# A change to a kernel

A Trainium2 kernel in Tile. Each change is traced through the code before it is run; then its result is given, and at the end why.

## The inputs

From the reference program:

~~~python
D_MODEL = 1024
BATCH = 1
SEQ = 256
DEPTH = 2
CHUNK = 64
Q_BLOCK = 128
N_BRANCH = 3
BRANCH_W = D_MODEL
EPS = 1e-6
FOX_HD = 64
FOX_HEADS = BRANCH_W // FOX_HD
SSM_HD = 64
SSM_HEADS = BRANCH_W // SSM_HD
SSM_W = SSM_HEADS * SSM_HD
SSM_GROUPS = 4
SSM_STATE = 128
SSM_CONV_K = 4
SSM_CONV_DIM = SSM_W + 2 * SSM_GROUPS * SSM_STATE
DIFF_HD = 64
DIFF_HEADS = BRANCH_W // (2 * DIFF_HD)
DIFF_QK_W = DIFF_HEADS * 2 * DIFF_HD
DIFF_V_W = DIFF_HEADS * 2 * DIFF_HD
ROPE_THETA = 500000.0
ROT_DIM = DIFF_HD // 4
SPLIT_SIZES = (
    BRANCH_W, BRANCH_W, BRANCH_W, FOX_HEADS, BRANCH_W,
    SSM_W, SSM_CONV_DIM, SSM_HEADS,
    DIFF_QK_W, DIFF_QK_W, DIFF_V_W, DIFF_V_W,
    N_BRANCH * D_MODEL,
)
N_IN = sum(SPLIT_SIZES)
kernel_name = 'hybrid_fox_ssd_diffattn_streaming'
_drawn_inputs = setup_inputs
def setup_inputs(seed: int = 0) -> dict:
    key = jax.random.key(seed)
    ks = jax.random.split(key, 16)
    f32 = jnp.float32
    x = jax.random.normal(ks[0], (BATCH, SEQ, D_MODEL), f32)
    norm_w = 1.0 + 0.02 * jax.random.normal(ks[1], (DEPTH, D_MODEL), f32)
    w_in = jax.random.normal(ks[2], (DEPTH, D_MODEL, N_IN), f32) * D_MODEL ** -0.5
    b_forget = jax.random.uniform(ks[3], (DEPTH, FOX_HEADS), f32, minval=1.0, maxval=4.0)
    conv_w = jax.random.normal(ks[4], (DEPTH, SSM_CONV_K, SSM_CONV_DIM), f32) * SSM_CONV_K ** -0.5
    conv_b = 0.01 * jax.random.normal(ks[5], (DEPTH, SSM_CONV_DIM), f32)
    dt0 = jnp.exp(jax.random.uniform(ks[6], (DEPTH, SSM_HEADS), f32,
                                     minval=math.log(1e-3), maxval=math.log(1e-1)))
    dt_bias = dt0 + jnp.log(-jnp.expm1(-dt0))
    a_log = jnp.log(jax.random.uniform(ks[7], (DEPTH, SSM_HEADS), f32, minval=1.0, maxval=16.0))
    d_skip = 1.0 + 0.02 * jax.random.normal(ks[8], (DEPTH, SSM_HEADS), f32)
    ssm_norm_w = 1.0 + 0.02 * jax.random.normal(ks[9], (DEPTH, SSM_W), f32)
    diff_lambda = 0.1 * jax.random.normal(ks[10], (DEPTH, 4, DIFF_HD), f32)
    subln_w = 1.0 + 0.02 * jax.random.normal(ks[11], (DEPTH, 2 * DIFF_HD), f32)
    w_branch = jax.random.normal(ks[12], (DEPTH, N_BRANCH, BRANCH_W, D_MODEL), f32) * BRANCH_W ** -0.5
    w_out = jax.random.normal(ks[13], (DEPTH, D_MODEL, D_MODEL), f32) * D_MODEL ** -0.5
    final_norm_w = 1.0 + 0.02 * jax.random.normal(ks[14], (D_MODEL,), f32)
    return {'x': x, 'norm_w': norm_w, 'w_in': w_in, 'b_forget': b_forget, 'conv_w': conv_w,
            'conv_b': conv_b, 'dt_bias': dt_bias, 'a_log': a_log, 'd_skip': d_skip,
            'ssm_norm_w': ssm_norm_w, 'diff_lambda': diff_lambda, 'subln_w': subln_w,
            'w_branch': w_branch, 'w_out': w_out, 'final_norm_w': final_norm_w}
def setup_inputs(seed=0):
    import zlib
    import numpy as np
    out = dict(_drawn_inputs(seed))
    spreads = {}
    factors = {'conv_b': 5.626,
     'd_skip': 6.725,
     'ssm_norm_w': 4.139,
     'diff_lambda': 4.025,
     'subln_w': 8.0,
     'final_norm_w': 2.873}
    for name, (base, spread) in spreads.items():
        noise = np.random.default_rng([zlib.crc32(name.encode()), seed]).standard_normal(out[name].shape)
        drawn = base * np.exp(spread * noise) if base else spread * noise
        out[name] = jnp.asarray(drawn.astype(out[name].dtype))
    for name, factor in factors.items():
        out[name] = (out[name] * factor).astype(out[name].dtype)
    return out
~~~

## The kernel

This version passes the check below.

~~~python
import math
from contextlib import ExitStack
import numpy as np
import concourse.bass as bass
import concourse.tile as tile
from concourse import mybir
from concourse.masks import make_identity
from concourse._compat import with_exitstack
F32 = mybir.dt.float32
F32R = mybir.dt.float32r
AF = mybir.ActivationFunctionType
ALU = mybir.AluOpType
AX = mybir.AxisListType
P = 128
D = 1024
T = 256
DEPTH = 2
EPS = 1e-6
NEG = -1.0e30
BIG = 3.0e38
KT = D // P
UNITS = 4
KU = KT // UNITS
FQ, FK, FV, FF, FG = 0, 1024, 2048, 3072, 3088
SZ, SX, SB, SC, SDT = 4112, 5136, 6160, 6672, 7184
DQ, DK, DV, DG, MG = 7200, 8224, 9248, 10272, 11296
BUDGET = 3.0
URGENT = 3000
WARM = 24
BEHIND = 1
ACTSQ = (2, 4)
def rope_tables():
    pos = np.arange(T, dtype=np.float32)
    inv = np.float32(500000.0) ** (-np.arange(0, 16, 2, dtype=np.float32) / np.float32(16))
    ang = (pos[:, None] * inv[None, :]).astype(np.float32)
    c, s = np.cos(ang).T, np.sin(ang).T
    cos = np.tile(np.concatenate([c, c]), (8, 1))
    sin = np.tile(np.concatenate([-s, s]), (8, 1))
    return np.ascontiguousarray(np.stack([cos, sin], axis=1).astype(np.float32))
def chunk_list():
    names = []
    names += [("fv0", [("w", FV, 512)]), ("fv1", [("w", FV + 512, 272)]),
              ("fv2", [("w", FV + 784, 240), ("w", FF, 16), ("w", SDT, 16)])]
    col = dict(fq0=FQ, fk0=FK, fg0=FG, fq1=FQ + 512, fk1=FK + 512, fg1=FG + 512,
               sB=SB, sC=SC, sx0=SX, sx1=SX + 512, sz0=SZ, sz1=SZ + 512,
               dq0=DQ, dk0=DK, dv0=DV, dv1=DV + 512, dq1=DQ + 512, dk1=DK + 512, dg0=DG, dg1=DG + 512)
    col.update({f"mg{n}{c}": MG + n * D + 512 * c for n in range(3) for c in range(2)})
    order = ["fq0", "fk0", "fg0", "fq1", "fk1", "fg1", "sB", "sC", "sx0", "sx1", "mg00", "mg01", "wb00", "wb01",
             "sz0", "sz1", "dq0", "dk0", "dv0", "dv1", "dq1", "dk1", "dg0", "dg1",
             "mg10", "mg11", "wb10", "wb11", "mg20", "mg21", "wb20", "wb21", "wo0", "wo1"]
    for k in order:
        if k in col:
            names.append((k, [("w", col[k], 512)]))
        elif k[:2] == "wb":
            names.append((k, [("b" + k[2], 512 * int(k[3]), 512)]))
        else:
            names.append((k, [("o", 512 * int(k[2]), 512)]))
    out, off = [], 0
    for l in range(DEPTH):
        for k, parts in names:
            n = sum(p[2] for p in parts)
            out.append((l, k, parts, off, n))
            off += D * n
    return out, off
def pack_weights(w_in, w_branch, w_out):
    chunks, total = chunk_list()
    flat = np.empty(total, w_in.dtype)
    for l, k, parts, off, n in chunks:
        src = []
        for t, c, m in parts:
            a = w_in[l] if t == "w" else w_out[l] if t == "o" else w_branch[l, int(t[1])]
            src.append(a[:, c:c + m])
        a = np.concatenate(src, axis=1) if len(src) > 1 else src[0]
        flat[off:off + D * n] = a.reshape(UNITS, KU, P, n).transpose(0, 2, 1, 3).reshape(-1)
    return flat
def pack_small(conv_w, conv_b, ssm_norm_w, subln_w):
    rows = np.concatenate([conv_w.reshape(DEPTH, 64, P), conv_b.reshape(DEPTH, 16, P),
                           ssm_norm_w.reshape(DEPTH, 8, P), subln_w.reshape(DEPTH, 1, P)], axis=1)
    return np.ascontiguousarray(rows.transpose(0, 2, 1))
@with_exitstack
def trunk(ctx: ExitStack, tc: tile.TileContext, x, norm_w, weights, small, vectors,
          final_norm_w, rope_t, out):
    nc = tc.nc
    V, S, G, PE = nc.vector, nc.scalar, nc.gpsimd, nc.tensor
    const = ctx.enter_context(tc.tile_pool(name="const", bufs=1))
    wraw = ctx.enter_context(tc.tile_pool(name="wraw", bufs=4))
    wsp = ctx.enter_context(tc.tile_pool(name="wsp", bufs=8))
    ap = ctx.enter_context(tc.tile_pool(name="ap", bufs=20))
    sp = ctx.enter_context(tc.tile_pool(name="sp", bufs=5))
    tp = ctx.enter_context(tc.tile_pool(name="tp", bufs=2))
    sm = ctx.enter_context(tc.tile_pool(name="sm", bufs=2))
    dr = ctx.enter_context(tc.tile_pool(name="dr", bufs=1, space=bass.MemoryType.DRAM))
    pp = ctx.enter_context(tc.tile_pool(name="pp", bufs=3, space=bass.MemoryType.PSUM))
    pq = ctx.enter_context(tc.tile_pool(name="pq", bufs=3, space=bass.MemoryType.PSUM))
    pt = ctx.enter_context(tc.tile_pool(name="pt", bufs=2, space=bass.MemoryType.PSUM))
    SMALL = nc.sync
    def a4(shape=None):
        return ap.tile(shape or [P, 4, 256], F32, name="a4")
    def halves():
        return tuple([ap.tile([P, 4, 256], F32R, name="a4") for _ in range(2)] for _ in range(2))
    def at(half, kt):
        return half[kt // 4][:, kt % 4, :]
    def bank(pool, name):
        return pool.tile([P, 512], F32, name=name)
    ident = const.tile([P, P], F32, name="ident")
    upper = const.tile([P, P], F32, name="upper")
    ones = const.tile([P, P], F32, name="ones")
    bmask = const.tile([P, 384], F32, name="bmask")
    mhalf = const.tile([P, 8], F32, name="mhalf")
    rot = const.tile([P, 2, T], F32, name="rot")
    def constants():
        make_identity(nc, ident)
        G.memset(ones, 1.0)
        G.memset(upper, 1.0)
        G.affine_select(out=upper, in_=upper, pattern=[[1, P]], compare_op=ALU.is_ge,
                        fill=0.0, base=0, channel_multiplier=-1)
        G.memset(bmask, 0.0)
        G.memset(bmask[0:64, 64:P], NEG)
        G.memset(bmask[0:64, 320:384], NEG)
        G.memset(mhalf, -0.5)
    par = [dict() for _ in range(DEPTH)]
    def load_params(l):
        d = par[l]
        lam_init = 0.8 - 0.6 * math.exp(-0.3 * l)
        pT = const.tile([P, 89], F32, name=f"pT{l}")
        nc.sync.dma_start(pT, small[l])
        br = const.tile([P, 320], F32, name=f"br{l}")
        nc.sync.dma_start(br, vectors[l].partition_broadcast(P))
        V.tensor_scalar(out=pT[:, 0:80], in0=pT[:, 0:80], scalar1=0.5, scalar2=None, op0=ALU.mult)
        V.tensor_scalar(out=pT[:, 88:89], in0=pT[:, 88:89], scalar1=0.5 * (1.0 - lam_init),
                        scalar2=None, op0=ALU.mult)
        d["conv"] = lambda j, k: pT[:, k * 16 + j:k * 16 + j + 1]
        d["convb"] = lambda j: pT[:, 64 + j:65 + j]
        d["snw"] = lambda j: pT[:, 80 + j:81 + j]
        d["subln"] = pT[:, 88:89]
        d["bias"] = br[:, 0:32]
        S.activation(out=br[:, 32:48], in_=br[:, 32:48], func=AF.Exp)
        d["ea"] = br[:, 32:48]
        d["dskip"] = br[:, 48:64]
        lv = br[:, 64:320].rearrange("p (a d) -> p a d", d=64)
        ls = const.tile([P, 2], F32, name=f"ls{l}")
        V.tensor_tensor(out=lv[:, 0::2, :], in0=lv[:, 0::2, :], in1=lv[:, 1::2, :], op=ALU.mult)
        V.tensor_reduce(out=ls, in_=lv[:, 0::2, :], axis=AX.X, op=ALU.add)
        S.activation(out=ls, in_=ls, func=AF.Exp)
        nlam = const.tile([P, 1], F32, name=f"nlam{l}")
        V.tensor_tensor(out=nlam, in0=ls[:, 1:2], in1=ls[:, 0:1], op=ALU.subtract)
        V.tensor_scalar(out=nlam, in0=nlam, scalar1=-lam_init, scalar2=None, op0=ALU.add)
        d["nlam"] = nlam
    def rstd_of(ss, n, eps, width):
        r = sm.tile([P, 8], F32, name="rstd")
        V.tensor_scalar(out=r[:, 0:width], in0=ss, scalar1=1.0 / n, scalar2=eps,
                        op0=ALU.mult, op1=ALU.add)
        G.tensor_tensor(out=r[:, 0:width], in0=r[:, 0:width], in1=mhalf[:, 0:width], op=ALU.pow)
        return r
    def split_bank(ps, hi, lo, scale=None):
        if scale is None:
            return (S.copy(out=hi, in_=ps),
                    V.tensor_tensor(out=lo, in0=ps, in1=hi.bitcast(F32), op=ALU.subtract))
        else:
            S.activation(out=hi, in_=ps, func=AF.Copy, scale=scale)
            V.scalar_tensor_tensor(out=lo, in0=ps, scalar=scale, in1=hi.bitcast(F32),
                                   op0=ALU.mult, op1=ALU.subtract)
    def split_rows(src, hi, lo, tt, c):
        ps = bank(pt, "pt")
        for j in range(4):
            PE.transpose(ps[:, j * P:(j + 1) * P],
                         src[:, (4 * c + j) * P:(4 * c + j + 1) * P], ident)
        ts = slice(tt * P, (tt + 1) * P)
        return split_bank(ps.rearrange("p (j t) -> p j t", t=P), hi[c][:, :, ts], lo[c][:, :, ts])
    def norm_scale(ss):
        V.tensor_reduce(out=ss[:, 0:1], in_=ss, axis=AX.X, op=ALU.add)
        return rstd_of(ss[:, 0:1], D, EPS, 1)
    def norm_apply(xt, xs, r, wb, c):
        cs = slice(512 * c, 512 * c + 512)
        V.scalar_tensor_tensor(out=xs[:, cs], in0=xt[:, cs], scalar=r[:, 0:1], in1=wb[:, cs],
                               op0=ALU.mult, op1=ALU.mult)
    chunks, _ = chunk_list()
    def load_chunk(off, total, after=None, behind=()):
        units = []
        for u in range(UNITS):
            raw = wraw.tile([P, KU * 512], F32, name="raw")[:, 0:KU * total]
            o = off + u * KU * P * total
            ins = nc.sync.dma_start(raw, weights[o:o + KU * P * total].rearrange("(p f) -> p f", p=P)).ins
            if u == BEHIND:
                for late in behind:
                    tc.add_manual_dep(late, ins.name, mybir.DependencyInfo(
                        mybir.DependencyClass.NoSync, mybir.DependencyReason.DATA), reason="order")
            hi = wsp.tile([P, KU * 512], F32R, name="whi")[:, 0:KU * total]
            lo = wsp.tile([P, KU * 512], F32R, name="wlo")[:, 0:KU * total]
            with ExitStack() as es:
                if u > 0 and after:
                    for ins in after:
                        es.enter_context(tc.issue_after(ins))
                S.copy(out=hi, in_=raw)
                V.tensor_tensor(out=lo, in0=raw, in1=hi.bitcast(F32), op=ALU.subtract)
            units.append(tuple(t.rearrange("p (k n) -> p k n", k=KU) for t in (hi, lo)))
        return units, total
    ORDER = [(u, k, i) for u in range(UNITS) for k in range(KU) for i in range(3)]
    EARLY = [(u, k, i) for u, i in ((0, 0), (0, 1), (0, 2), (1, 0), (1, 2), (1, 1),
                                    (2, 0), (2, 2), (2, 1), (3, 0), (3, 2), (3, 1)) for k in range(KU)]
    def bform(ch, act, tt, order=ORDER):
        units, n = ch
        ahi, alo = act
        ps = bank(pp, "pp")
        for u, k, i in order:
            whi, wlo = units[u]
            kt = u * KU + k
            ts = slice(tt * P, (tt + 1) * P)
            a, w = ((ahi, whi), (ahi, wlo), (alo, whi))[i]
            PE.matmul(ps[:, 0:n], lhsT=at(a, kt)[:, ts], rhs=w[:, k, 0:n],
                      start=((u, k, i) == order[0]), stop=((u, k, i) == order[-1]))
        return ps
    def aform(ch, act, jj):
        units, n = ch
        ahi, alo = act
        ps = bank(pp, "pp")
        for u in range(UNITS):
            whi, wlo = units[u]
            for k in range(KU):
                kt = u * KU + k
                for j in range(2):
                    c0 = (2 * jj + j) * P
                    for i, (w, a) in enumerate(((whi, ahi), (whi, alo), (wlo, ahi))):
                        PE.matmul(ps[:, j * T:(j + 1) * T], lhsT=w[:, k, c0:c0 + P], rhs=at(a, kt),
                                  start=(kt == 0 and j == 0 and i == 0), stop=(kt == KT - 1 and j == 1 and i == 2))
        return ps
    scr_x = dr.tile([2, P, D], F32, name="scr_x")
    L = [dict() for _ in range(DEPTH)]
    def make_h(l, tt, xt, xs, ss, gap):
        st = L[l]
        if tt == 0:
            st["hT"] = halves()
        with tc.high_priority(URGENT):
            r = norm_scale(ss)
            for c in range(2):
                norm_apply(xt, xs, r, st["nwb"], c)
        yield gap
        with tc.high_priority(URGENT):
            for c in range(2):
                st["split"] = split_rows(xs, st["hT"][0], st["hT"][1], tt, c)
        st[f"h{tt}"] = True
    def load_nwb(l):
        wb = a4([P, D])
        nc.sync.dma_start(wb, norm_w[l].partition_broadcast(P))
        L[l]["nwb"] = wb
    jobs = []
    slot = [0]
    def start_job(gen, *args):
        jobs.append([gen(*args), slot[0]])
    def pump(budget):
        slot[0] += 1
        i = 0
        while i < len(jobs):
            gen, ready = jobs[i]
            if ready > slot[0]:
                i += 1
                continue
            if budget <= 0 and not (len(jobs[i]) > 2):
                i += 1
                continue
            try:
                r = next(gen)
            except StopIteration:
                jobs.pop(i)
                continue
            if r == "wait":
                pass
            else:
                gap, cost = r if isinstance(r, tuple) else (r, 0.0)
                jobs[i][1] = slot[0] + gap
                budget -= cost
            i += 1
        return budget
    def need(l, *names):
        while any(k not in L[l] for k in names):
            yield "wait"
    def small_chain(l, ps_by_tt):
        st, pr = L[l], par[l]
        v = sm.tile([P, 2, 32], F32, name="sc_v", bufs=1)
        for tt in range(2):
            V.tensor_tensor(out=v[:, tt, :], in0=ps_by_tt[tt], in1=pr["bias"], op=ALU.add)
        V.tensor_scalar(out=v[:, :, 0:16], in0=v[:, :, 0:16], scalar1=-1.0, scalar2=None, op0=ALU.mult)
        m = sm.tile([P, 2, 32], F32, name="sc_m", bufs=1)
        V.scalar_tensor_tensor(out=m, in0=v, scalar=-1.0, in1=v, op0=ALU.mult, op1=ALU.min)
        S.activation(out=m, in_=m, func=AF.Exp)
        s = sm.tile([P, 2, 32], F32, name="sc_s", bufs=1)
        V.tensor_scalar(out=s, in0=m, scalar1=2.0, scalar2=None, op0=ALU.add)
        V.reciprocal(out=s, in_=s)
        V.tensor_tensor(out=s, in0=s, in1=m, op=ALU.mult)
        q = sm.tile([P, 2, 32], F32, name="sc_q", bufs=1)
        V.tensor_tensor(out=q, in0=s, in1=s, op=ALU.mult)
        p = sm.tile([P, 2, 32], F32, name="sc_p", bufs=1)
        V.tensor_scalar(out=p, in0=q, scalar1=2.0 / 15, scalar2=None, op0=ALU.mult)
        for c in (13, 11, 9, 7, 5, 3):
            V.scalar_tensor_tensor(out=p, in0=p, scalar=2.0 / c, in1=q, op0=ALU.add, op1=ALU.mult)
        V.scalar_tensor_tensor(out=p, in0=p, scalar=2.0, in1=s, op0=ALU.add, op1=ALU.mult)
        lm = sm.tile([P, 2, 32], F32, name="sc_l")
        V.scalar_tensor_tensor(out=lm, in0=v, scalar=0.0, in1=p, op0=ALU.max, op1=ALU.add)
        dt = sm.tile([P, 2, 16], F32, name="sc_dt")
        V.tensor_copy(dt, lm[:, :, 16:32])
        for tt in range(2):
            V.scalar_tensor_tensor(out=lm[:, tt, 16:32], in0=lm[:, tt, 16:32], scalar=-1.0,
                                   in1=pr["ea"], op0=ALU.mult, op1=ALU.mult)
        yield 2, 1.5
        ps = bank(pq, "pq")
        for tt in range(2):
            PE.matmul(ps[:, tt * 16:(tt + 1) * 16], lhsT=upper, rhs=lm[:, tt, 16:32],
                      start=True, stop=True)
        acs = sm.tile([P, 2, 16], F32, name="sc_acs")
        V.tensor_copy(acs, ps[:, 0:32].rearrange("p (t h) -> p t h", h=16))
        pf = bank(pq, "pq")
        PE.matmul(pf[0:32, 0:P], lhsT=lm[:, 0, :], rhs=upper, start=True, stop=True)
        PE.matmul(pf[0:32, P:T], lhsT=lm[:, 1, :], rhs=upper, start=True, stop=False)
        PE.matmul(pf[0:16, P:T], lhsT=lm[:, 0, 0:16], rhs=ones, start=False, stop=True)
        cum = sm.tile([32, T], F32, name="sc_cum", bufs=1)
        V.tensor_copy(cum, pf[0:32, 0:T])
        V.tensor_scalar(out=cum[0:16], in0=cum[0:16], scalar1=8.0, scalar2=None, op0=ALU.mult)
        scr = dr.tile([32, T], F32, name=f"scr{l}")
        SMALL.dma_start(scr, cum)
        st.update(dt=dt, acs=acs, scr=scr)
    SPANS = ((0, slice(0, P)), (1, slice(P, 384)))
    LOH, HIH = slice(0, 64), slice(64, P)
    def stack_q(src, dst):
        for q, main, rest in zip(dst, (LOH, HIH), (HIH, LOH)):
            S.copy(out=q[main], in_=src[main])
            V.tensor_tensor(out=q[rest], in0=src[main], in1=q[main].bitcast(F32), op=ALU.subtract)
    def stack_k(src, dst, klo):
        khi = tp.tile([P, 2, T], F32R, name="khi", bufs=1)
        S.copy(out=khi, in_=src)
        for k, main, rest in zip(dst, (LOH, HIH), (HIH, LOH)):
            S.copy(out=k[main], in_=src[main])
            S.copy(out=k[rest], in_=src[main])
        V.tensor_tensor(out=klo, in0=src, in1=khi.bitcast(F32), op=ALU.subtract)
    def split_qk(key, src, tiles, jj):
        d = [t[:, 2 * jj:2 * jj + 2, :] for t in tiles]
        if key[1] == "q":
            stack_q(src, d)
        else:
            stack_k(src, d[0:2], d[2])
    def f4():
        return ap.tile([P, 4, 256], F32R, name="a4")
    def scores(st, pre, c, j, i, sc, bias, nm, rs):
        q, k, kl = st[f"{pre}q{c}"][i], st[f"{pre}k{c}"][i], st[f"{pre}k{c}"][2]
        r = HIH if i else LOH
        ps = bank(pq, "pq")
        for o, qs, n in ((0, slice(0, P), P), (P, slice(P, T), T)):
            PE.matmul(ps[:, o:o + n], lhsT=q[:, j, qs], rhs=k[:, j, 0:n], start=True, stop=False)
            PE.matmul(ps[:, o:o + n], lhsT=q[r, j, qs], rhs=kl[r, j, 0:n], start=False, stop=True)
        for t, sl in SPANS:
            V.tensor_tensor_reduce(out=sc[:, sl], in0=ps[:, sl], in1=bias[:, sl], scale=-0.125, scalar=BIG,
                                   op0=ALU.add, op1=ALU.min, accum_out=nm[:, t:t + 1])
        for t, sl in SPANS:
            S.activation(out=sc[:, sl], in_=sc[:, sl], func=AF.Exp, scale=-1.0,
                         bias=nm[:, t:t + 1], accum_out=rs[:, t:t + 1])
    def fox(l):
        st = L[l]
        yhi, ylo = halves()
        st["_yA"] = [(yhi, ylo), 0]
        for b in range(8):
            start_job(fox_pair, l, b, yhi, ylo)
    def fox_pair(l, b, yhi, ylo):
        st = L[l]
        c, j = b // 4, b % 4
        yield from need(l, "scr")
        sc = sp.tile([P, 2, 384], F32, name="sc")
        rows = st["scr"][2 * b:2 * b + 2, :]
        SMALL.dma_start(sc[:, :, 0:P], rows[:, 0:P].partition_broadcast(P))
        SMALL.dma_start(sc[:, :, P:384], rows.partition_broadcast(P))
        for i in (0, 2):
            v = sc[:, :, i * P:(i + 1) * P]
            G.affine_select(out=v, in_=v, pattern=[[0, 2], [-1, P]], compare_op=ALU.is_ge,
                            fill=NEG, base=0, channel_multiplier=1)
        yield 1, 0.0
        yield from need(l, f"fq{c}", f"fk{c}")
        nm = sm.tile([P, 2, 2], F32, name="nm")
        rs = sm.tile([P, 2, 2], F32, name="rs")
        for i in range(2):
            scores(st, "f", c, j, i, sc[:, i, :], sc[:, i, :], nm[:, i, :], rs[:, i, :])
        ri = sm.tile([P, 2, 2], F32, name="ri")
        V.reciprocal(out=ri, in_=rs)
        V.tensor_scalar(out=ri, in0=ri, scalar1=0.5, scalar2=None, op0=ALU.mult)
        for i in range(2):
            for t, sl in SPANS:
                V.tensor_scalar(out=sc[:, i, sl], in0=sc[:, i, sl], scalar1=ri[:, i, t:t + 1],
                                scalar2=None, op0=ALU.mult)
        yield 2, 2.2
        yield from need(l, "fv", f"fg{c}")
        pTs = []
        for i in range(2):
            ps = bank(pq, "pq")
            for t in range(3):
                PE.transpose(ps[:, t * P:(t + 1) * P], sc[:, i, t * P:(t + 1) * P], ident)
            pT = tp.tile([P, 384], F32, name="pT", bufs=3)
            S.copy(out=pT, in_=ps[:, 0:384])
            pTs.append(pT)
        yield 1, 0.0
        po = bank(pt, "pt")
        for i in range(2):
            h = 2 * b + i
            r = slice(64 * i, 64 * i + 64)
            v0, v1 = st["fv"]
            PE.matmul(po[r, 0:T], lhsT=v0[:, h * 64:(h + 1) * 64], rhs=pTs[i][:, 0:T],
                      start=True, stop=False)
            PE.matmul(po[r, P:T], lhsT=v1[:, h * 64:(h + 1) * 64], rhs=pTs[i][:, T:384],
                      start=False, stop=True)
        yt = sc[:, 0, 0:T]
        V.tensor_tensor(out=yt, in0=po[:, 0:T], in1=st[f"fg{c}"][:, j, :], op=ALU.mult)
        S.copy(out=at(yhi, b), in_=yt)
        V.tensor_tensor(out=at(ylo, b), in0=yt, in1=at(yhi, b).bitcast(F32), op=ALU.subtract)
        st["_yA"][1] += 1
        if st["_yA"][1] == 8:
            st["yA"] = st["_yA"][0]
        yield 1, 0.75
    def conv_tile(l, u, xc, j):
        pr = par[l]
        S.activation(out=xc, in_=u, func=AF.Identity, scale=pr["conv"](j, 3), bias=pr["convb"](j))
        for k in (2, 1, 0):
            s = 3 - k
            V.scalar_tensor_tensor(out=xc[:, s:T], in0=u[:, 0:T - s], scalar=pr["conv"](j, k),
                                   in1=xc[:, s:T], op0=ALU.mult, op1=ALU.add)
    def ssd(l):
        st = L[l]
        st["_s"] = dict(n=0)
        start_job(ssd_cb, l)
        for c in range(2):
            for tt in range(2):
                start_job(ssd_x, l, c, tt)
        for g in range(4):
            start_job(ssd_group, l, g)
        for tt in range(2):
            start_job(ssd_norm, l, tt)
    def ssd_cb(l):
        st = L[l]
        yield from need(l, "sB", "sC")
        yield 1
        bT, cT = st["sB"], st["sC"]
        cb = []
        for gp in range(2):
            ps = bank(pq, "pq")
            for i in range(2):
                for b in range(2):
                    o = (2 * i + b) * P
                    PE.matmul(ps[:, o:o + P], lhsT=bT[:, 2 * gp + i, b * P:(b + 1) * P],
                              rhs=cT[:, 2 * gp + i, b * P:(b + 1) * P], start=True, stop=True)
            m = sm.tile([P, 4, P], F32, name="cb")
            V.tensor_tensor(out=m, in0=ps.rearrange("p (a b) -> p a b", b=P),
                            in1=upper.unsqueeze(1).broadcast_to([P, 4, P]), op=ALU.mult)
            cb.append(m)
        ps = bank(pt, "pt")
        for g in range(4):
            PE.transpose(ps[:, g * P:(g + 1) * P], bT[:, g, 0:P], ident)
        btok = sm.tile([P, 512], F32, name="btok", bufs=1)
        S.copy(out=btok, in_=ps)
        e1 = sm.tile([P, 16], F32, name="e1")
        S.activation(out=e1, in_=st["acs"][:, 1, :], func=AF.Exp)
        st.update(cb=cb, btok=btok, e1=e1)
        yield 1, 1.2
    def ssd_x(l, c, tt):
        st, pr = L[l], par[l]
        yield from need(l, f"sx{c}", "dt")
        yield 1
        xc = st[f"sx{c}"]
        if c == 0:
            st[f"xdt{tt}"] = a4([P, D])
            st[f"ys{tt}"] = a4([P, D])
        xdt, y = st[f"xdt{tt}"], st[f"ys{tt}"]
        ps = bank(pt, "pt")
        for j in range(4):
            PE.transpose(ps[:, j * P:(j + 1) * P], xc[:, j, tt * P:(tt + 1) * P], ident)
        p3 = ps.rearrange("p (h d) -> p h d", d=64)
        hs = slice(8 * c, 8 * c + 8)
        o3 = lambda t: t[:, 512 * c:512 * c + 512].rearrange("p (h d) -> p h d", d=64)
        V.tensor_tensor(out=o3(xdt), in0=p3,
                        in1=st["dt"][:, tt, hs].unsqueeze(2).broadcast_to([P, 8, 64]), op=ALU.mult)
        V.tensor_tensor(out=o3(y), in0=p3,
                        in1=pr["dskip"][:, hs].unsqueeze(2).broadcast_to([P, 8, 64]), op=ALU.mult)
        st[f"x{c}{tt}"] = True
        yield 1, 1.2
    def ssd_group(l, g):
        st = L[l]
        c = g // 2
        yield from need(l, "acs", "cb", f"x{c}0", f"x{c}1")
        acs = st["acs"]
        dc = a4()
        SMALL.dma_start(dc, st["scr"][16 + 4 * g:20 + 4 * g, :].partition_broadcast(P))
        yield 1
        if g == 0:
            st["xdd"] = a4([P, D])
            st["st0"] = a4([P, D])
        xdd, st0 = st["xdd"], st["st0"]
        xdt = [st["xdt0"], st["xdt1"]]
        y = [st["ys0"], st["ys1"]]
        ds = sm.tile([P, 4], F32, name="ds")
        V.tensor_tensor(out=ds, in0=dc[:, :, P - 1], in1=acs[:, 0, 4 * g:4 * g + 4], op=ALU.subtract)
        S.activation(out=ds, in_=ds, func=AF.Exp)
        gs = slice(256 * g, 256 * g + 256)
        for i in range(4):
            for b in range(2):
                bs = slice(b * P, (b + 1) * P)
                V.tensor_scalar(out=dc[:, i, bs], in0=dc[:, i, bs],
                                scalar1=acs[:, b, 4 * g + i:4 * g + i + 1], scalar2=0.0,
                                op0=ALU.subtract, op1=ALU.min)
        S.activation(out=dc, in_=dc, func=AF.Exp)
        V.tensor_tensor(out=xdd[:, gs].rearrange("p (h d) -> p h d", d=64),
                        in0=xdt[0][:, gs].rearrange("p (h d) -> p h d", d=64),
                        in1=ds.unsqueeze(2).broadcast_to([P, 4, 64]), op=ALU.mult)
        V.tensor_tensor(out=dc, in0=dc,
                        in1=st["cb"][c][:, 2 * (g % 2):2 * (g % 2) + 2, :].rearrange("p b k -> p (b k)")
                        .unsqueeze(1).broadcast_to([P, 4, 256]), op=ALU.mult)
        yield 2, 3.2
        ps = bank(pt, "pt")
        PE.matmul(ps[:, 0:256], lhsT=st["btok"][:, g * P:(g + 1) * P], rhs=xdd[:, gs], start=True, stop=True)
        S.copy(out=st0[:, gs], in_=ps[:, 0:256])
        ps = bank(pq, "pq")
        for b in range(2):
            for i in range(4):
                h = 4 * g + i
                PE.matmul(ps[:, b * 256 + i * 64:b * 256 + (i + 1) * 64],
                          lhsT=dc[:, i, b * P:(b + 1) * P], rhs=xdt[b][:, h * 64:(h + 1) * 64],
                          start=True, stop=True)
        for b in range(2):
            V.tensor_tensor(out=y[b][:, gs], in0=y[b][:, gs], in1=ps[:, b * 256:(b + 1) * 256], op=ALU.add)
        yield 1, 0.7
        ps = bank(pq, "pq")
        PE.matmul(ps[:, 0:256], lhsT=st["sC"][:, g, P:T], rhs=st0[:, gs], start=True, stop=True)
        tmp = xdd[:, gs]
        V.tensor_tensor(out=tmp.rearrange("p (h d) -> p h d", d=64),
                        in0=ps[:, 0:256].rearrange("p (h d) -> p h d", d=64),
                        in1=st["e1"][:, 4 * g:4 * g + 4].unsqueeze(2).broadcast_to([P, 4, 64]), op=ALU.mult)
        V.tensor_tensor(out=y[1][:, gs], in0=y[1][:, gs], in1=tmp, op=ALU.add)
        st["_s"]["n"] += 1
        if st["_s"]["n"] == 4:
            st["ysd"] = True
        yield 1, 0.7
    def ssd_norm(l, tt):
        st = L[l]
        yield from need(l, "ysd", f"sz{tt}")
        y = st[f"ys{tt}"]
        V.tensor_tensor(out=y, in0=y, in1=st[f"sz{tt}"], op=ALU.mult)
        ss = sm.tile([P, 4], F32, name="ss4")
        for g in range(4):
            gs = slice(256 * g, 256 * g + 256)
            S.activation(out=st["xdt0"][:, gs], in_=y[:, gs], func=AF.Square, accum_out=ss[:, g:g + 1])
        r = rstd_of(ss, 256, 4.0 * EPS, 4)
        yield 1, 1.2
        for g in range(4):
            gs = slice(256 * g, 256 * g + 256)
            V.tensor_scalar(out=y[:, gs], in0=y[:, gs], scalar1=r[:, g:g + 1], scalar2=None, op0=ALU.mult)
        yield 1, 0.8
        if tt == 1:
            start_job(transposed, l, "yB", [st["ys0"], st["ys1"]], lambda j: par[l]["snw"](j))
    def transposed(l, name, y, scale):
        yield 1
        yhi, ylo = halves()
        for j2 in range(4):
            ps = bank(pt, "pt")
            for i in range(2):
                j = 2 * j2 + i
                for tt in range(2):
                    PE.transpose(ps[:, i * T + tt * P:i * T + (tt + 1) * P], y[tt][:, j * P:(j + 1) * P], ident)
            for i in range(2):
                j = 2 * j2 + i
                split_bank(ps[:, i * T:(i + 1) * T], at(yhi, j), at(ylo, j), scale(j))
            if j2 == 3:
                L[l][name] = (yhi, ylo)
            if j2 % 2:
                yield (1, 1.6)
    swap = [i ^ 8 for i in range(32)]
    def rope(l, c):
        st = L[l]
        q, k = st[f"_dq{c}"], st[f"_dk{c}"]
        rp = tp.tile([P, 2, T], F32, name="rp", bufs=1)
        views = []
        for hp_ in range(2):
            for t, src in enumerate((q, k)):
                for m in range(2):
                    b0 = 64 * hp_ + 32 * t + 16 * m
                    views.append((rp[b0:b0 + 16], src[64 * m:64 * m + 16, 2 * hp_:2 * hp_ + 2, :]))
        for d_, s_ in views:
            SMALL.dma_start(d_, s_)
        yield 1
        sw = tp.tile([P, 2, T], F32, name="sw")
        V.stream_shuffle(out=sw, in_=rp, mask=swap)
        V.tensor_tensor(out=sw, in0=sw, in1=rot[:, 1, :].unsqueeze(1).broadcast_to([P, 2, T]), op=ALU.mult)
        V.tensor_tensor(out=rp, in0=rp, in1=rot[:, 0, :].unsqueeze(1).broadcast_to([P, 2, T]), op=ALU.mult)
        V.tensor_tensor(out=rp, in0=rp, in1=sw, op=ALU.add)
        for d_, s_ in views:
            SMALL.dma_start(s_, d_)
        yield 1, 2.4
        for key, src in ((f"dq{c}", q), (f"dk{c}", k)):
            tiles = [f4() for _ in range(2 if key[1] == "q" else 3)]
            for jj in range(2):
                split_qk(key, src[:, 2 * jj:2 * jj + 2, :], tiles, jj)
            st[key] = tiles
            yield 1, 1.2 if key[1] == "k" else 2.4
    def diff(l):
        L[l]["_d"] = 0
        for h in range(8):
            start_job(diff_head, l, h)
    def diff_head(l, h):
        st, pr = L[l], par[l]
        c, j = h // 4, h % 4
        yield from need(l, f"dq{c}", f"dk{c}")
        sc = sp.tile([P, 2, 384], F32, name="sc")
        nm = sm.tile([P, 2, 2], F32, name="dnm")
        rs = sm.tile([P, 2, 2], F32, name="drs")
        for i in range(2):
            scores(st, "d", c, j, i, sc[:, i, :], bmask, nm[:, i, :], rs[:, i, :])
        ri = sm.tile([P, 2, 2], F32, name="dri")
        V.reciprocal(out=ri, in_=rs)
        V.tensor_scalar(out=ri[:, 1, :], in0=ri[:, 1, :], scalar1=pr["nlam"], scalar2=None, op0=ALU.mult)
        for t, sl in SPANS:
            V.tensor_scalar(out=sc[:, 1, sl], in0=sc[:, 1, sl], scalar1=ri[:, 1, t:t + 1], scalar2=None,
                            op0=ALU.mult)
            V.scalar_tensor_tensor(out=sc[:, 0, sl], in0=sc[:, 0, sl], scalar=ri[:, 0, t:t + 1],
                                   in1=sc[:, 1, sl], op0=ALU.mult, op1=ALU.add)
        yield 2, 2.3
        yield from need(l, "dv", "dg")
        if "yd0" not in st:
            st["yd0"], st["yd1"] = a4([P, D]), a4([P, D])
        ps = bank(pq, "pq")
        for t in range(3):
            PE.transpose(ps[:, t * P:(t + 1) * P], sc[:, 0, t * P:(t + 1) * P], ident)
        pT = tp.tile([P, 384], F32, name="pT", bufs=3)
        S.copy(out=pT, in_=ps[:, 0:384])
        yield 1, 0.0
        v0, v1 = st["dv"]
        po = bank(pt, "pt")
        hs = slice(h * P, (h + 1) * P)
        PE.matmul(po[:, 0:P], lhsT=pT[:, 0:P], rhs=v0[:, hs], start=True, stop=True)
        PE.matmul(po[:, P:T], lhsT=pT[:, P:T], rhs=v0[:, hs], start=True, stop=False)
        PE.matmul(po[:, P:T], lhsT=pT[:, T:384], rhs=v1[:, hs], start=False, stop=True)
        ss = sm.tile([P, 2], F32, name="ss2")
        junk = sc[:, 1, 0:P]
        for tt in range(2):
            S.activation(out=junk, in_=po[:, tt * P:(tt + 1) * P], func=AF.Square, accum_out=ss[:, tt:tt + 1])
        r = rstd_of(ss, P, EPS, 2)
        for tt in range(2):
            V.scalar_tensor_tensor(out=st[f"yd{tt}"][:, hs], in0=po[:, tt * P:(tt + 1) * P],
                                   scalar=r[:, tt:tt + 1], in1=st["dg"][tt][:, hs],
                                   op0=ALU.mult, op1=ALU.mult)
        st["_d"] += 1
        yield 1, 0.5
        if st["_d"] == 8 and "_dt" not in st:
            st["_dt"] = True
            start_job(transposed, l, "yC", [st["yd0"], st["yd1"]], lambda j: pr["subln"])
    def plan(l):
        st = L[l]
        items = []
        def put(t, c0, ps, n):
            S.copy(out=t[:, c0:c0 + n], in_=ps[:, 0:n])
        def two(key):
            if key not in st:
                st[key] = [a4([P, D]) for _ in range(2)]
            return st[key]
        def v_evac(key, c0, n, last, extra=None):
            def f(tt, ps):
                put(two("_" + key)[tt], c0, ps, n)
                if extra:
                    extra(tt, ps)
                if last and tt == 1:
                    st[key] = st["_" + key]
            return f
        def fv_small(tt, ps):
            st.setdefault("_sm", {})[tt] = ps
            if tt == 1:
                start_job(small_chain, l, [st["_sm"][t][:, 240:272] for t in range(2)])
        def gate_evac(key, c0, last):
            def f(tt, ps):
                t = two("_" + key)[tt][:, c0:c0 + 512]
                S.activation(out=t, in_=ps, func=AF.Tanh, scale=0.5)
                V.scalar_tensor_tensor(out=t, in0=t, scalar=1.0, in1=ps, op0=ALU.add, op1=ALU.mult)
                if last and tt == 1:
                    st[key] = st["_" + key]
                    for i in range(2):
                        st[f"{key}{i}"] = st[key][i]
            return f
        def mg_evac(nb, c):
            def f(jj, ps):
                if jj == 0:
                    st[f"mg{nb}{c}"] = a4()
                S.activation(out=st[f"mg{nb}{c}"][:, 2 * jj:2 * jj + 2, :],
                             in_=ps.rearrange("p (a t) -> p a t", t=T), func=AF.Tanh, scale=0.5)
            return f
        def t_evac(key):
            def f(jj, ps):
                if jj == 0:
                    st["_" + key] = [f4() for _ in range(2 if key[1] == "q" else 3)]
                split_qk(key, ps.rearrange("p (a t) -> p a t", t=T), st["_" + key], jj)
                if jj == 1:
                    st[key] = st["_" + key]
            return f
        def r_evac(key):
            def f(jj, ps):
                if jj == 0:
                    st["_" + key] = a4()
                S.copy(out=st["_" + key][:, 2 * jj:2 * jj + 2, :], in_=ps.rearrange("p (a t) -> p a t", t=T))
                if jj == 1 and key[:2] == "dk":
                    start_job(rope, l, int(key[2]))
            return f
        def g_evac(key):
            def f(jj, ps):
                if jj == 0:
                    st["_" + key] = a4()
                t = st["_" + key][:, 2 * jj:2 * jj + 2, :]
                p3 = ps.rearrange("p (a t) -> p a t", t=T)
                S.activation(out=t, in_=p3, func=AF.Tanh, scale=0.5)
                V.scalar_tensor_tensor(out=t, in0=t, scalar=1.0, in1=p3, op0=ALU.add, op1=ALU.mult)
                if jj == 1:
                    st[key] = st["_" + key]
            return f
        def c_evac(key, j0):
            def f(jj, ps):
                if jj == 0:
                    st["_" + key] = a4()
                t = st["_" + key]
                u = tp.tile([P, 2, T], F32, name="sw")
                S.copy(out=u, in_=ps.rearrange("p (a t) -> p a t", t=T))
                for i in range(2):
                    conv_tile(l, u[:, i, :], t[:, 2 * jj + i, :], j0 + 2 * jj + i)
                sl = t[:, 2 * jj:2 * jj + 2, :]
                S.activation(out=u, in_=sl, func=AF.Tanh)
                V.scalar_tensor_tensor(out=sl, in0=u, scalar=1.0, in1=sl, op0=ALU.add, op1=ALU.mult)
                if jj == 1:
                    st[key] = t
            return f
        def wb_evac(nb, c):
            def f(jj, ps):
                js = slice(2 * jj, 2 * jj + 2)
                p3 = ps.rearrange("p (a t) -> p a t", t=T)
                t = st[f"mg{nb}{c}"][:, js, :]
                if nb == 0 and jj == 0:
                    st[f"m{c}"] = st[f"mg{nb}{c}"]
                m = st[f"m{c}"][:, js, :]
                V.scalar_tensor_tensor(out=t, in0=t, scalar=1.0, in1=p3, op0=ALU.add, op1=ALU.mult)
                if nb > 0:
                    V.tensor_tensor(out=m, in0=m, in1=t, op=ALU.add)
                if nb == 2:
                    if jj == 0 and c == 0:
                        st["mT"] = halves()
                    hi, lo = (z[c][:, js, :] for z in st["mT"])
                    S.copy(out=hi, in_=m)
                    V.tensor_tensor(out=lo, in0=m, in1=hi.bitcast(F32), op=ALU.subtract)
            return f
        def wo_evac(c):
            def f(tt, ps):
                cs = slice(512 * c, 512 * c + 512)
                xr = st["xres"][tt]
                if c == 0:
                    st[f"xs{tt}"] = (a4([P, D]), sm.tile([P, 4], F32, name="ss"))
                xs, ss = st[f"xs{tt}"]
                last = l + 1 == DEPTH
                with tc.high_priority(URGENT):
                    for q in range(2):
                        qs = slice(512 * c + 256 * q, 512 * c + 256 * q + 256)
                        V.scalar_tensor_tensor(out=xr[:, qs], in0=ps[:, 256 * q:256 * q + 256], scalar=0.5,
                                               in1=xr[:, qs], op0=ALU.mult, op1=ALU.add)
                        S.activation(out=xs[:, qs], in_=xr[:, qs], func=AF.Square,
                                     accum_out=ss[:, 2 * c + q:2 * c + q + 1])
                if c == 1 and not last:
                    SMALL.dma_start(scr_x[tt], xr)
                    start_job(make_h, l + 1, tt, xr, xs, ss, 1)
                if c == 1 and last:
                    with tc.high_priority(URGENT):
                        xw = a4([P, D])[:, 0:512]
                        V.tensor_tensor(out=xw, in0=xr[:, cs], in1=st["fw"][:, cs], op=ALU.mult)
                        r = norm_scale(ss)
                        S.activation(out=xs[:, cs], in_=xw, func=AF.Copy, scale=r[:, 0:1])
                        norm_apply(xr, xs, r, st["fw"], 0)
                        for cc in range(2):
                            oc = slice(512 * cc, 512 * cc + 512)
                            nc.sync.dma_start(out[0, tt * P:(tt + 1) * P, oc], xs[:, oc])
            return f
        def start(gen):
            return lambda: gen(l)
        def h():
            return st["hT"]
        def A(key, ev, pre=None, act=h, wait=None):
            items.append(dict(kind="A", n=1, act=act, evac=[ev], pre=pre, wait=wait, l=l, key=key))
        def B(key, evs, act=h, pre=None, wait=None):
            items.append(dict(kind="B", n=len(evs), act=act, evac=evs, pre=pre, wait=wait, l=l, key=key))
        B("fv0", [v_evac("fv", 0, 512, False), v_evac("fv", 512, 272, False)])
        B("fv2", [v_evac("fv", 784, 240, True, fv_small)])
        A("fq0", t_evac("fq0"), pre=start(fox))
        A("fk0", t_evac("fk0"))
        A("fg0", g_evac("fg0"))
        A("fq1", t_evac("fq1"))
        A("fk1", t_evac("fk1"))
        A("fg1", g_evac("fg1"))
        A("sB", c_evac("sB", 8), pre=start(ssd))
        A("sC", c_evac("sC", 12))
        A("sx0", c_evac("sx0", 0))
        A("sx1", c_evac("sx1", 4))
        def mgroup(nb):
            for c in range(2):
                A(f"mg{nb}{c}", mg_evac(nb, c))
        def wgroup(nb, key):
            for c in range(2):
                A(f"wb{nb}{c}", wb_evac(nb, c), act=lambda: st[key], wait=key)
        mgroup(0)
        wgroup(0, "yA")
        for c in range(2):
            B(f"sz{c}", [gate_evac("sz", 512 * c, c == 1)])
        A("dq0", r_evac("dq0"), pre=start(diff))
        A("dk0", r_evac("dk0"))
        for c in range(2):
            B(f"dv{c}", [v_evac("dv", 512 * c, 512, c == 1)])
        A("dq1", r_evac("dq1"))
        A("dk1", r_evac("dk1"))
        for c in range(2):
            B(f"dg{c}", [gate_evac("dg", 512 * c, c == 1)])
        mgroup(1)
        wgroup(1, "yB")
        mgroup(2)
        def load_res():
            st["xres"] = [a4([P, D]) for _ in range(2)]
            for tt in range(2):
                src = x[0, tt * P:(tt + 1) * P, :] if l == 0 else scr_x[tt]
                nc.sync.dma_start(st["xres"][tt], src)
            if l + 1 < DEPTH:
                load_nwb(l + 1)
            else:
                st["fw"] = a4([P, D])
                nc.sync.dma_start(st["fw"], final_norm_w.partition_broadcast(P))
        for c in range(2):
            A(f"wb2{c}", wb_evac(2, c), act=lambda: st["yC"], wait="yC", pre=load_res if c else None)
        B("wo0", [wo_evac(0), wo_evac(1)], act=lambda: st["mT"])
        return items
    items = plan(0) + plan(1)
    queue = list(chunks)
    loaded = []
    def prefetch(n, after=None, behind=()):
        while queue and n > 0:
            l_, k_, _, off, m = queue.pop(0)
            loaded.append((l_, k_, load_chunk(off, m, after, behind)))
            n -= 1
    constants()
    xt = [a4([P, D]) for _ in range(2)]
    def load_x(tt):
        for c in range(2):
            cs = slice(512 * c, 512 * c + 512)
            yield nc.sync.dma_start(xt[tt][:, cs], x[0, tt * P:(tt + 1) * P, cs]).ins
    warm = bank(pq, "pq")
    for i in range(WARM):
        PE.transpose(warm[:, (i % 4) * P:(i % 4 + 1) * P], ident, ident)
    list(load_x(0))
    load_nwb(0)
    x1 = list(load_x(1))
    for tt in range(2):
        xs, ss = a4([P, D]), sm.tile([P, 4], F32, name="ss")
        with tc.high_priority(URGENT):
            for q in range(4):
                qs = slice(256 * q, 256 * q + 256)
                if q < ACTSQ[tt]:
                    S.activation(out=xs[:, qs], in_=xt[tt][:, qs], func=AF.Square, accum_out=ss[:, q:q + 1])
                else:
                    V.tensor_tensor_reduce(out=xs[:, qs], in0=xt[tt][:, qs], in1=xt[tt][:, qs], scale=1.0,
                                           scalar=0.0, op0=ALU.mult, op1=ALU.add, accum_out=ss[:, q:q + 1])
        g = make_h(0, tt, xt[tt], xs, ss, 1)
        next(g)
        if tt == 0:
            for _ in g:
                pass
            prefetch(1, [i.ins for i in L[0]["split"]], x1)
            prefetch(1)
        else:
            jobs.append([g, 1])
    for idx, it in enumerate(items):
        if it["key"] == "dq0" and it["l"] == 0:
            with tc.issue_after(L[0]["split"][0].ins), tc.issue_after(L[0]["split"][1].ins):
                load_params(1)
            nc.sync.dma_start(rot, rope_t)
        if it["pre"]:
            it["pre"]()
        l = it["l"]
        if it["wait"]:
            n = 0
            while it["wait"] not in L[l]:
                assert jobs
                pump(100.0)
                n += 1
            if n > 1:
                print("forced", l, it["key"], n)
        prefetch(it["n"])
        got = [loaded.pop(0) for _ in range(it["n"])]
        assert got[0][:2] == (l, it["key"]), (got[0][:2], it["key"])
        if idx == 0:
            ch, act = got[0][2], it["act"]()
            it["evac"][0](0, bform(ch, act, 0, EARLY))
            while "h1" not in L[0]:
                pump(BUDGET)
            it["evac"][0](1, bform(ch, act, 1))
            pump(BUDGET)
            got, it["evac"] = got[1:], it["evac"][1:]
            with tc.issue_after(L[0]["split"][0].ins), tc.issue_after(L[0]["split"][1].ins):
                load_params(0)
        for s in range(2):
            for (_, _, ch), ev in zip(got, it["evac"]):
                if it["kind"] == "A":
                    ev(s, aform(ch, it["act"](), s))
                else:
                    if "h1" not in L[l] and s == 1:
                        pump(0.0)
                        assert "h1" in L[l]
                    ev(s, bform(ch, it["act"](), s))
                pump(BUDGET)
    while jobs:
        pump(100.0)
def kernel(x, norm_w, w_in, b_forget, conv_w, conv_b, dt_bias, a_log, d_skip, ssm_norm_w, diff_lambda,
           subln_w, w_branch, w_out, final_norm_w):
    import concourse.bacc as bacc
    from concourse.bass_utils import run_bass_kernel_spmd
    g = np.ascontiguousarray
    vectors = np.concatenate([b_forget, dt_bias, a_log, d_skip, np.reshape(diff_lambda, (DEPTH, 256))], axis=1)
    named = [("x", x), ("norm_w", norm_w),
             ("weights", pack_weights(np.asarray(w_in), np.asarray(w_branch), np.asarray(w_out))),
             ("small", pack_small(*(np.asarray(a) for a in (conv_w, conv_b, ssm_norm_w, subln_w)))),
             ("vectors", vectors), ("final_norm_w", final_norm_w), ("rope", rope_tables())]
    nc = bacc.Bacc("TRN2", target_bir_lowering=False, num_devices=1)
    arrays, args = {}, []
    for name, a in named:
        a = g(a)
        arrays[f"in_{name}_dram"] = a
        args.append(nc.dram_tensor(f"in_{name}_dram", a.shape, mybir.dt.from_np(a.dtype),
                                   kind="ExternalInput").ap())
    args.append(nc.dram_tensor("out_0_dram", (1, T, D), F32, kind="ExternalOutput").ap())
    with tile.TileContext(nc, schedule_with_timeline_sim=True) as tc:
        trunk(tc, *args)
    r = run_bass_kernel_spmd(nc, [arrays], core_ids=[0])
    return r.results[0]["out_0_dram"]
~~~

## The check

Each version is built for the chip and then run in the instruction-level simulator with its race detector on. The run must end, and the outputs must be finite and agree with the reference within bounds. A version can fail by a data race, a semaphore race, a deadlock, NaN or inf, wrong values, a read of memory that it has not written, or a refusal by the build. The simulator fills memory that was never written with NaN and refuses most reads of bytes that still belong to an earlier tile. Tile gives a tile its slot at its first write; tiles of one tag take their slots in the order in which the code first writes them, while other ready work may be reordered; a deadlock over slots is found when the kernel is built.

## Change 1, to the kernel above

~~~diff
--- before.py
+++ after.py
@@ -324,28 +324,26 @@
         for q, main, rest in zip(dst, (LOH, HIH), (HIH, LOH)):
             S.copy(out=q[main], in_=src[main])
             V.tensor_tensor(out=q[rest], in0=src[main], in1=q[main].bitcast(F32), op=ALU.subtract)
-    def stack_k(src, dst, klo):
-        khi = tp.tile([P, 2, T], F32R, name="khi", bufs=1)
-        S.copy(out=khi, in_=src)
-        for k, main, rest in zip(dst, (LOH, HIH), (HIH, LOH)):
+    def stack_k(src, dst, dlo):
+        for k, kl, main, rest in zip(dst, dlo, (LOH, HIH), (HIH, LOH)):
             S.copy(out=k[main], in_=src[main])
+            V.tensor_tensor(out=kl[main], in0=src[main], in1=k[main].bitcast(F32), op=ALU.subtract)
             S.copy(out=k[rest], in_=src[main])
-        V.tensor_tensor(out=klo, in0=src, in1=khi.bitcast(F32), op=ALU.subtract)
+            S.copy(out=kl[rest], in_=kl[main].bitcast(F32))
     def split_qk(key, src, tiles, jj):
         d = [t[:, 2 * jj:2 * jj + 2, :] for t in tiles]
         if key[1] == "q":
             stack_q(src, d)
         else:
-            stack_k(src, d[0:2], d[2])
+            stack_k(src, d[0:2], d[2:4])
     def f4():
         return ap.tile([P, 4, 256], F32R, name="a4")
     def scores(st, pre, c, j, i, sc, bias, nm, rs):
-        q, k, kl = st[f"{pre}q{c}"][i], st[f"{pre}k{c}"][i], st[f"{pre}k{c}"][2]
-        r = HIH if i else LOH
+        q, k, kl = st[f"{pre}q{c}"][i], st[f"{pre}k{c}"][i], st[f"{pre}k{c}"][2 + i]
         ps = bank(pq, "pq")
         for o, qs, n in ((0, slice(0, P), P), (P, slice(P, T), T)):
             PE.matmul(ps[:, o:o + n], lhsT=q[:, j, qs], rhs=k[:, j, 0:n], start=True, stop=False)
-            PE.matmul(ps[:, o:o + n], lhsT=q[r, j, qs], rhs=kl[r, j, 0:n], start=False, stop=True)
+            PE.matmul(ps[:, o:o + n], lhsT=q[:, j, qs], rhs=kl[:, j, 0:n], start=False, stop=True)
         for t, sl in SPANS:
             V.tensor_tensor_reduce(out=sc[:, sl], in0=ps[:, sl], in1=bias[:, sl], scale=-0.125, scalar=BIG,
                                    op0=ALU.add, op1=ALU.min, accum_out=nm[:, t:t + 1])
@@ -588,7 +586,7 @@
             SMALL.dma_start(s_, d_)
         yield 1, 2.4
         for key, src in ((f"dq{c}", q), (f"dk{c}", k)):
-            tiles = [f4() for _ in range(2 if key[1] == "q" else 3)]
+            tiles = [f4() for _ in range(2 if key[1] == "q" else 4)]
             for jj in range(2):
                 split_qk(key, src[:, 2 * jj:2 * jj + 2, :], tiles, jj)
             st[key] = tiles
@@ -685,7 +683,7 @@
         def t_evac(key):
             def f(jj, ps):
                 if jj == 0:
-                    st["_" + key] = [f4() for _ in range(2 if key[1] == "q" else 3)]
+                    st["_" + key] = [f4() for _ in range(2 if key[1] == "q" else 4)]
                 split_qk(key, ps.rearrange("p (a t) -> p a t", t=T), st["_" + key], jj)
                 if jj == 1:
                     st[key] = st["_" + key]
~~~

### Trace

1. Hunks in order.
   - `stack_k(src, dst, dlo)`: the `khi` tile (tag in `tp`, 2 KiB) goes. Two lo tiles are written: `kl[main]` by VectorE, `kl[rest]` by a ScalarE copy from `kl[main]`.
   - `split_qk`: passes `d[2:4]`, so a k key needs four tiles.
   - `scores`: `kl` is tile `2 + i`. The second matmul contracts all 128 partitions.
   - `rope` and `t_evac`: `f4()` is called 4 times instead of 3 for a k key, on tag `a4` of pool `ap` (`bufs=20`).

2. Does the arithmetic still give q·k? `stack_q` puts q_hi on `main` and q_lo on `rest`. Tile k has k_hi on both halves, so the first matmul gives (q_hi+q_lo)·k_hi. The new `kl` has k_lo on both halves, so the second gives (q_hi+q_lo)·k_lo. The old form lacked only q_lo·k_lo, so values become slightly closer to exact. The `start`/`stop` flags are unchanged and cover the same columns.

3. Operand legality. For i=1, `main` is partitions 64–127. `in0=src[main]`, `in1=k[main]` and `out=kl[main]` all start at 64, so the two-SBUF-input quadrant hazard does not arise in the rope path. In `t_evac`, `src` is PSUM and is the only PSUM tensor input. The copy `kl[rest]` from `kl[main]` shifts between partitions 0 and 64, the same shape of move as `S.copy(out=k[rest], in_=src[main])`. It reads as F32 and writes F32R, as the other splits do.

4. Is every row of `kl` written before the matmul reads it? For tile 2, LOH is `main` and HIH is `rest`; tile 3 is the reverse. `jj` 0 and 1 cover j=0..3, and `st[key]` is set only after both. No row is unwritten. Tile derives the waits from these accesses, including VectorE's `kl[main]` before ScalarE's read of it.

5. SBUF space: `bufs=20` fixes the `ap` pool at 20 slots of 4 KiB, and `khi` is removed. Space falls. The open question is whether 20 slots still suffice for the tiles alive at once.

6. Fox region, layer 0. The pump costs are unchanged, so the Python order is too. `fk0` is written with hT 4, fv 2 and fq0 2 live, making 12. fg0 and fq1 bring 15. Pairs 0–3 score in the pumps at slots 10 and 11, before fq1, so fq0 and fk0 can be released. When `fk1` is written, live tiles are hT 4, fv 2, y's first half 2, fq1 2, fk1 4 and perhaps fg0 1: at most 15. This place closes under 20.

7. The SSD stretch holds no k tiles: pairs 4–7 score in slots 16–17, before `sB`. Its count is as before.

8. Diff region, first half. Slots counted by `pump`:
   - After wb01, hT 4 and m 2 (`st["m0"]`, `st["m1"]` are mg00/mg01) stay. hT is needed up to mg21 and m up to wb21.
   - `transposed` for yB writes its four halves at slots 41–42 and they stay until wb11. ys0/ys1 are then free.
   - dv adds 2 at slots 43–44. `rope(0)` writes dq0 (2) at slot 44, after which `_dq0` is done, then dk0 (4) at slot 45.
   
   Live: hT 4 + m 2 + yB 4 + `_dk0` 1 + dv 2 + dq0 2 + dk0 4 = 19. It fits. Heads 0–3 score at slots 46–47 and free dq0 and dk0.

9. Diff region, second half. `_dq1` is written at item dq1 and `_dk1` at item dk1. `rope(1)` starts at slot 49, loads at 50 and rotates at 51. Item dg0 writes the two dg tiles around slots 51 and 52. At slot 52 rope writes dq1 (2), and `_dq1` has its last read. At slot 53, after dg1's first evac, rope writes dk1. Heads 0–3 are waiting on `need(l, "dv", "dg")`, heads 4–7 on `dk1`, so the full budget reaches rope. Live at that write:
   hT 4, m 2, yB 4, dv 2, dg 2, `_dk1` 1, dq1 2 = 17.
   The old three tiles made exactly 20. Four make 21. `stack_k` first-writes them in order k0, kl0, k1, kl1; the first three take slots 18–20, and `kl1` is the 21st.

10. Can any of the 20 be released without `kl1`?
   - `_dk1`: its last reads are the jj=1 split, which also writes `kl1`, and the jj=0 subtraction into `kl1` itself reads it. Held.
   - dq1, and k0, kl0, k1 of dk1: read by `scores` of heads 4–7; head 5's `q[1]`/`kl` pair and every i=1 score need `kl1`. Held.
   - dv, dg: read by heads 4–7 after their scores. Held.
   - hT: last read by the mg2 matmuls. Those come after mg10, whose `st["mg10"] = a4()` is a later first write of the same tag, so its PSUM bank is not evacuated. With `pp` at 3 banks, mg21 cannot be reached. Held.
   - yB: read by wb10/wb11, which come after mg10 and mg11 on `pp`; the four mg1 banks exceed 3 without evacuation. Held.
   - m: read by the wb1 and wb2 evacuations. Held.
   
   Nothing independent frees a slot. Running other ready work earlier does not help: heads 0–3 may finish once dg is complete, but heads 4–7 still hold dv and dg, and dq0/dk0 are already counted as gone.

11. Could a different order of first writes avoid it? Tiles of one tag are first written in code order, and mg10 comes after `kl1`. The 20 holders all precede `kl1`, so the count does not depend on timing.

12. Weighing: values, operands, initialization and space all close. The one fault is the 21st `a4` tile at layer 0's `rope(1)`: `kl1` waits for a slot whose holders all wait, directly or through `pp`, on `kl1`. It is certain on every schedule and should appear as a slot deadlock while the kernel is built, before any simulation.

Verdict before the run: it deadlocks (chance of passing: 4 in 100).

### Result

The version deadlocked.

~~~text
DeadlockException: Deadlock detected!
Tile a4_4284 (needed by I-4290, InstTensorTensor from kernel.py::330) is waiting for a slot of tag 'a4' (without tag= or offset=, a tile's tag is its name) of pool 'ap' (bufs=20); all of that tag's slots are held by a4_144, a4_145, a4_146, a4_147, a4_2504, a4_2675, a4_3460, a4_3461, a4_3462, a4_3463, a4_3608, a4_3609, a4_4066, a4_4176, a4_4177, a4_4220, a4_4221, a4_4281, a4_4282, a4_4283.
Tile pt_4509 (needed by I-4510, InstMatmult from kernel.py::628) is waiting for a slot of tag 'pt' (without tag= or offset=, a tile's tag is its name) of pool 'pt' (bufs=2); all of that tag's slots are held by pt_4485, pt_4497.
Tile pq_4545 (needed by I-4546, InstMatmult from kernel.py::345) is waiting for a slot of tag 'pq' (without tag= or offset=, a tile's tag is its name) of pool 'pq' (bufs=3); all of that tag's slots are held by pq_4366, pq_4394, pq_4536.
Tile dnm_4534 (needed by I-4541, InstCustomDveAnt from kernel.py::348) is waiting for a slot of tag 'dnm' (without tag= or offset=, a tile's tag is its name) of pool 'sm' (bufs=2); all of that tag's slots are held by dnm_4355, dnm_4383.
Tile whi_4653 (needed by I-4655, InstTensorCopy from kernel.py::194) is waiting for a slot of tag 'whi' (without tag= or offset=, a tile's tag is its name) of pool 'wsp' (bufs=8); all of that tag's slots are held by whi_4232, whi_4238, whi_4244, whi_4250, whi_4412, whi_4418, whi_4424, whi_4430.
Tile raw_4824 (needed by I-4825, InstDMACopy from kernel.py::183) is waiting for a slot of tag 'raw' (without tag= or offset=, a tile's tag is its name) of pool 'wraw' (bufs=4); all of that tag's slots are held by raw_4651, raw_4657, raw_4663, raw_4669.
Tile pp_4756 (needed by I-4757, InstMatmult from kernel.py::224) is waiting for a slot of tag 'pp' (without tag= or offset=, a tile's tag is its name) of pool 'pp' (bufs=3); all of that tag's slots are held by pp_4434, pp_4561, pp_4675.
[cut]
~~~

## Trying a fix

Steps 9 and 10 found this fault: `a4_4284`, first written by `I-4290`, is `kl1`, the fourth tile of `dk1`, and the twenty listed holders are theirs. A repair can supply a 21st slot within the space, which keeps the fourth tile, the change's purpose.

~~~diff
--- before.py
+++ after.py
@@ -86,5 +86,5 @@
     wraw = ctx.enter_context(tc.tile_pool(name="wraw", bufs=4))
     wsp = ctx.enter_context(tc.tile_pool(name="wsp", bufs=8))
-    ap = ctx.enter_context(tc.tile_pool(name="ap", bufs=20))
+    ap = ctx.enter_context(tc.tile_pool(name="ap", bufs=21))
     sp = ctx.enter_context(tc.tile_pool(name="sp", bufs=5))
     tp = ctx.enter_context(tc.tile_pool(name="tp", bufs=2))
@@ -568,5 +568,5 @@
         st = L[l]
         q, k = st[f"_dq{c}"], st[f"_dk{c}"]
-        rp = tp.tile([P, 2, T], F32, name="rp", bufs=1)
+        rp = tp.tile([P, 2, T], F32, name="sw")
         views = []
         for hp_ in range(2):
~~~

With 21 slots, `kl1` is written and the later `a4` demand exceeds the original by the same one tile. The slot costs 4 KiB; removing `khi` and sharing `sw` return 2 KiB each, so space equals the passing kernel's. The new risk is `rope` taking both `sw` slots, but no `c_evac` tile falls between `rp` and `sw`. A PSUM cycle hidden behind the first fault remains possible, though unlikely. Chance of passing: 88 in 100.

The patched version passed the check.

The run confirms that 21 `ap` slots end the slot deadlock and that the version builds within the space; it was not run on a chip. The patch cures the fault and keeps all four k tiles. It gives up the separate `rp` slot: `rope` now uses both `sw` slots, so the next user of that tag waits for one of them. Neither hunk was tested alone, so the need to share `sw` is not proven. A 21st slot is one repair and not the only kind: an order of the code that leaves one `a4` tile fewer live at the first write of `kl1` would also free a slot.

## Why change 1 failed

A tile whose tag has no free slot waits until a holder's last reader is done, and here each of those readers waits, directly or through PSUM banks and `dnm` slots, on that tile or on an `a4` tile first written after it. That tiles of one tag are first written in code order comes from the check's text; the slot count comes from the message. What protected these lines before was the three-tile k key: `rope(1)` filled exactly 20 slots, and its last split could then run and release `_dk1`.

On a chip. The build stops while the instructions are being ordered, so no program exists and nothing reaches a chip.

The trace in hindsight. The forecast before the run was right. Step 9 decided it, and its count holds: 17 live plus four makes 21.

Step 10 is false in "heads 0–3 may finish once dg is complete": their output goes to `yd0`/`yd1`, `a4` tiles first written after `kl1`, so they stall too, and two `pt` banks stay held.

Step 10 also leaves a gap. It does not close `q[0]`, `k0` and `kl0`, which among the scores only those of i=0 read. The message closes it: `dnm` with `bufs=2` stops a further head, likely head 6, and `pq` is full.

The doubt in step 5, whether 20 slots suffice, is settled: they do not. With 21 the patched version passed.

To carry over. When a change adds a tile to a tag whose slots are all in use, list the live tiles at its first write, and check whether each holder's last reader waits, directly or through another pool's slots, on the added tile or on a tile of that tag that the code first writes later.
